# A change to a kernel

A Trainium2 kernel in raw Bass. Each change is traced through the code before it is run; then its result is given, and at the end why.

## The inputs

From the reference program:

~~~python
D_MODEL = 1024
BATCH = 1
SEQ = 1024
DEPTH = 2
GRID_W = 64
CTX_LEN = 256
Q_BLOCK = 128
ROPE_BASE = 10000.0
RMS_EPS = 1e-6
LN_EPS = 1e-5
MLA_HEADS = 8
MLA_Q_LORA = 384
MLA_KV_LORA = 256
MLA_NOPE = 64
MLA_ROPE = 32
MLA_V = 64
MLA_QK = MLA_NOPE + MLA_ROPE
MLA_SCALE = MLA_QK ** -0.5
HEAD_DIM = 64
GQA_HEADS = 8
GQA_KV_HEADS = 2
GQA_GROUP = GQA_HEADS // GQA_KV_HEADS
GQA_SCALE = HEAD_DIM ** -0.5
MIX_WIDTH = MLA_HEADS * MLA_V + GQA_HEADS * HEAD_DIM
IN_SPLITS = (MLA_Q_LORA,
             MLA_Q_LORA + MLA_KV_LORA,
             MLA_Q_LORA + MLA_KV_LORA + MLA_ROPE,
             MLA_Q_LORA + MLA_KV_LORA + MLA_ROPE + GQA_HEADS * HEAD_DIM,
             MLA_Q_LORA + MLA_KV_LORA + MLA_ROPE + (GQA_HEADS + GQA_KV_HEADS) * HEAD_DIM)
IN_COLS = MLA_Q_LORA + MLA_KV_LORA + MLA_ROPE + (GQA_HEADS + 2 * GQA_KV_HEADS) * HEAD_DIM
N_GROUPS = 4
EXPERTS_PER_GROUP = 8
N_EXPERTS = N_GROUPS * EXPERTS_PER_GROUP
TOP_K = 2
D_FF_EXPERT = 512
MOE_BLOCK = 128
def setup_inputs(seed: int = 0) -> dict:
    key = jax.random.key(seed)
    ks = jax.random.split(key, 26)
    f32 = jnp.float32
    L, D = DEPTH, D_MODEL
    def nrm(k, shape, scale):
        return jax.random.normal(k, shape, f32) * scale
    return {
        "x": nrm(ks[0], (BATCH, SEQ, D), 1.0),
        "c": nrm(ks[1], (BATCH, D), 1.0),
        "ctx": nrm(ks[2], (BATCH, CTX_LEN, D), 1.0),
        "c_ctx": nrm(ks[3], (D,), 1.0),
        "w_ada": nrm(ks[4], (L, D, 6 * D), D ** -0.5),
        "b_ada": nrm(ks[5], (L, 6 * D), 0.02),
        "w_in": nrm(ks[6], (L, D, IN_COLS), D ** -0.5),
        "g_q_a": 1.0 + nrm(ks[7], (L, MLA_Q_LORA), 0.02),
        "w_q_b": nrm(ks[8], (L, MLA_Q_LORA, MLA_HEADS * MLA_QK), MLA_Q_LORA ** -0.5),
        "g_kv_a": 1.0 + nrm(ks[9], (L, MLA_KV_LORA), 0.02),
        "w_kv_b": nrm(ks[10], (L, MLA_KV_LORA, MLA_HEADS * (MLA_NOPE + MLA_V)), MLA_KV_LORA ** -0.5),
        "g_gqa_q": 1.0 + nrm(ks[11], (L, HEAD_DIM), 0.02),
        "g_gqa_k": 1.0 + nrm(ks[12], (L, HEAD_DIM), 0.02),
        "w_o": nrm(ks[13], (L, MIX_WIDTH, D), MIX_WIDTH ** -0.5 * BETA),
        "ln1_g": 1.0 + nrm(ks[14], (L, D), 0.02),
        "ln1_b": nrm(ks[15], (L, D), 0.02),
        "w_router_grp": nrm(ks[16], (L, D, N_GROUPS), D ** -0.5),
        "b_router_grp": nrm(ks[17], (L, N_GROUPS), 0.01),
        "w_router_exp": nrm(ks[18], (L, D, N_EXPERTS), D ** -0.5),
        "b_router_exp": nrm(ks[19], (L, N_EXPERTS), 0.01),
        "w_gate": nrm(ks[20], (L, N_EXPERTS, D, D_FF_EXPERT), D ** -0.5),
        "w_up": nrm(ks[21], (L, N_EXPERTS, D, D_FF_EXPERT), D ** -0.5),
        "w_down": nrm(ks[22], (L, N_EXPERTS, D_FF_EXPERT, D), D_FF_EXPERT ** -0.5 * BETA),
        "ln2_g": 1.0 + nrm(ks[23], (L, D), 0.02),
        "ln2_b": nrm(ks[24], (L, D), 0.02),
    }
def setup_inputs(seed=0):
    import zlib
    import numpy as np
    out = dict(_drawn_inputs(seed))
    spreads = {}
    factors = {'ctx': 4.284,
     'g_q_a': 8.0,
     'g_kv_a': 8.0,
     'g_gqa_q': 8.0,
     'g_gqa_k': 8.0,
     'b_router_grp': 8.0,
     'b_router_exp': 6.266}
    for name, (base, spread) in spreads.items():
        noise = np.random.default_rng([zlib.crc32(name.encode()), seed]).standard_normal(out[name].shape)
        drawn = base * np.exp(spread * noise) if base else spread * noise
        out[name] = __import__('jax').numpy.asarray(drawn.astype(out[name].dtype))
    for name, factor in factors.items():
        out[name] = (out[name] * factor).astype(out[name].dtype)
    return out
~~~

## The kernel

This version passes the check below. Parts that the changes do not touch are left out, as marked.

~~~python
import numpy as np
import concourse.bass as bass
from concourse import mybir
from contextlib import ExitStack, contextmanager
F32 = mybir.dt.float32
I32 = mybir.dt.int32
F32R = mybir.dt.float32r
ALU = mybir.AluOpType
ACT = mybir.ActivationFunctionType
AX = mybir.AxisListType
P = 128
D = 1024
SEQ = 1024
CTX = 256
DEPTH = 2
KC = D // P
CT = CTX // P
LT = SEQ // P
NT = CT + LT
# ... lines 20 to 23 left out
H_MLA, QLORA, KVLORA, NOPE, ROPE, VD = 8, 384, 256, 64, 32, 64
QK = NOPE + ROPE
MLA_SCALE = QK ** -0.5
H_GQA, H_KV, HD = 8, 2, 64
# ... lines 28 to 33 left out
Z_ALL = Z_V + H_KV * HD
# ... lines 35 to 42 left out
NJ = NB + NB % 2 + 2
FAR = 1 << 20
class Chain:
    def __init__(self, eng, sem):
        self.eng, self.sem, self.base, self.n = eng, sem, 0, 0
    def start(self, base):
        self.base, self.n = base, 0
    def step(self, ins):
        ins.then_inc(self.sem, 1)
        self.n += 1
        return self.base + self.n
    def link(self, ins):
        self.eng.wait_ge(self.sem, self.step(ins) + 1)
# ... lines 56 to 66 left out
def projections(nc, A, S, C, R, layer):
    last_layer = layer == DEPTH - 1
    first_layer = layer == 0
    ZW = Z_ALL // 3
    with ExitStack() as cx:
# ... lines 72 to 74 left out
        def sem(name, start=1):
            return new_semaphore(f"{name}{layer}", start)
        w_in = sb("w_in", [P, KC, Z_ALL])
        w_q = sb("w_q", [P, QLORA // P, H_MLA * QK])
        w_kv = sb("w_kv", [P, KVLORA // P, H_MLA * (NOPE + VD)])
        g_col = sb("g_col", [P, 5])
        g_row = sb("g_row", [P, G_ALL, HD])
        mod = sb("mod", [P, 2, 2, KC])
        modt = sb("modt", [P, NT, 2, KC])
        xt = sb("xt", [P, D])
        hT = sb("hT", [P, KC, P])
# ... lines 86 to 101 left out
        qT = [sb(f"qT{n}", [QK, H_MLA, P], F32R) for n in range(2)]
        kT = [sb(f"kT{n}", [QK, H_MLA, P], F32R) for n in range(2)]
        gqT = sb("gqT", [P, H_GQA, P], F32R)
        gkT = sb("gkT", [P, 2 * H_KV, P], F32R)
# ... lines 106 to 111 left out
        if first_layer:
            ad_w = sb("ad_w", [P, AD_BUF, AD_K, AD_N])
            ad_row = sb("ad_row", [P, AD_STEPS, AD_Q])
            ad_c = sb("ad_c", [P, 2, KC])
            ad_silu = sb("ad_silu", [P, KC, 32])
# ... lines 117 to 120 left out
            mod_turned, mod_taken, ad_stored = sem("mod_turned"), sem("mod_taken"), sem("ad_stored")
        else:
            cy = sb("cy", [P, TOPK, D])
            cbc = sb("cbc", [P, 4, D])
            cx_in = sb("cx_in", [P, D])
            cv = sb("cv", [P, D])
            cu = sb("cu", [P, D])
            cn = sb("cn", [P, D])
            cstats = sb("cstats", [P, 2, 6])
            cmv = sb("cmv", [P, 2])
            cveps = sb("cveps", [P, 1])
            crstd = sb("crstd", [P, 1])
# ... lines 133 to 142 stand in the diff
        z_act, norm_in, norm_out, qa_ready = sem("z_act"), sem("norm_in"), sem("norm_out"), sem("qa_ready")
        up_full, up_act, up_dve = sem("up_full"), sem("up_act"), sem("up_dve")
        modt_ready, q_stored, eps_added = sem("modt_ready"), sem("q_stored"), sem("eps_added")
        g_hi, t_loaded = sem("g_hi"), sem("t_loaded")
        dve_step, act_step, pool_step = sem("dve_step"), sem("act_step"), sem("pool_step")
        block = cx.enter_context(nc.Block())
        PRE, A2, B1 = 8, 5, 16
        TG = 12
        NST = 7
        NPREP = 64 if first_layer else 128
        def ad_piece(step, q):
            at = step * AD_N
            w = A["w_ada"][at // (6 * D)].rearrange("(p a) n -> p a n", a=KC)
# ... lines 156 to 188 stand in the diff
            def gather(t):
                pool.dma_start(cy[:, :, :], S["y_s"].rearrange("(t p k) n -> t p k n", p=P, k=TOPK)[t]).then_inc(y_loaded, 16)
            def spread(t):
                pool.wait_ge(mv_ready, t + 2)
                nc.gpsimd.tensor_tensor(cveps[:, :], cmv[:, 1:2], C["eps"][:, 15:16], ALU.add).then_inc(c_veps, 1)
                pool.wait_ge(c_veps, t + 2)
                nc.gpsimd.tensor_tensor(crstd[:, :], cveps[:, :], C["mhalf"][:, 0:1], ALU.pow).then_inc(c_scaled, 1)
                pool.wait_ge(c_scaled, t + 2)
                nc.gpsimd.tensor_scalar(cshift[:, :], cmv[:, 0:1], crstd[:, 0:1], -1.0, ALU.mult, ALU.mult).then_inc(c_rstd, 1)
            def finish(t):
                pool.wait_ge(c_normed, t + 2)
                nc.gpsimd.tensor_tensor(cn[:, :], cn[:, :], cbc[:, 2, :], ALU.mult).then_inc(c_gained, 1)
# ... lines 201 to 204 left out
                nc.gpsimd.tensor_tensor(xt[:, :], cn[:, :], cbc[:, 3, :], ALU.add).then_inc(x_ready, 1)
            if not first_layer:
                gather(0)
            if first_layer:
# ... lines 209 to 213 left out
                bias = A["b_ada"].rearrange("l n -> (l n)").rearrange("(i j n) -> j i n", j=4, n=AD_Q)
                for j in range(4):
                    pool.dma_start(ad_row[32 * j:32 * j + 2, :, :], bias[j].partition_broadcast(2)).then_inc(ad_bias, 16)
# ... lines 217 to 219 left out
            with nc.allow_non_contiguous_dma(reason="a few thousand column entries"):
                if not first_layer:
                    for s in range(2):
                        for n, part in enumerate((0, 1)):
                            o = layer * 6 * D + part * D
                            pool.dma_start(mod[:, s, n, :], S["ada"][s, o:o + D].rearrange("(a p) -> p a", p=P)).then_inc(prep, 16)
                pool.dma_start(g_col[:, 0:3], A["g_q_a"][layer].rearrange("(a p) -> p a", p=P)).then_inc(prep, 16)
                pool.dma_start(g_col[:, 3:5], A["g_kv_a"][layer].rearrange("(a p) -> p a", p=P)).then_inc(prep, 16)
            pool.dma_start(r_a[:, 0, :], A["g_gqa_q"][layer].partition_broadcast(P)).then_inc(prep, 16)
            pool.dma_start(r_a[:, 1, :], A["g_gqa_k"][layer].partition_broadcast(P)).then_inc(prep, 16)
            def norm(t):
                pool.wait_ge(norm_in, t + 2)
                pool.wait_ge(act_step, 2 * t + 3)
                nc.gpsimd.tensor_tensor(ms[:, :], ms[:, :], C["eps"][:, 0:2 + G_ALL], ALU.add).then_inc(eps_added, 1)
# ... lines 234 to 240 stand in the diff
                    spread(t)
                    finish(t)
                pool.wait_ge(y_used, 4)
                gather(3)
                spread(2)
                for t in range(1, NT):
                    norm(t - 1)
                    if t + 1 < NT:
                        finish(t + 1)
                    if t + 2 < NT:
                        pool.wait_ge(y_used, t + 4)
# ... lines 252 to 255 left out
            else:
                def ad_load(step):
                    for q in range(AD_BUF):
                        pool.wait_ge(ad_used, AD_BUF * (step - 1) + q + 2)
                        pool.dma_start(ad_w[:, q], ad_piece(step, q)).then_inc(ad_full[q], 16)
# ... lines 261 to 266 left out
        def _(act):
            def part_a1(t, g):
                act.wait_ge(t_full, g + 2)
                act.wait_ge(z_full, 3 * t + 1)
                for k in range(4):
                    ins = nc.scalar.activation(hT[:, k, :], tp[0][:, k, :], ACT.Identity,
                                               bias=modt[:, bass.ds(t, 1), 0, k:k + 1].rearrange("p a b -> p (a b)"),
                                               scale=modt[:, bass.ds(t, 1), 1, k:k + 1].rearrange("p a b -> p (a b)"))
                ins.then_inc(freed[0], 1)
            def load_x(t):
                if first_layer:
                    src = A["ctx"][0] if isinstance(t, int) and t < CT else A["x"][0]
                    at = t if isinstance(t, int) and t < CT else t - CT
                else:
                    src, at = S["x_s"], t
                act.dma_start(xt[:, :], src.rearrange("(t p) n -> t p n", p=P)[bass.ds(at, 1)]
                              .rearrange("a p n -> p (a n)")).then_inc(x_loaded, 16)
            def load_old(t):
                act.wait_ge(c_used, t + 1)
                act.dma_start(cx_in[:, :], S["x_s"].rearrange("(t p) n -> t p n", p=P)[bass.ds(t, 1)]
                              .rearrange("a p n -> p (a n)")).then_inc(old_x, 16)
            def first_y(t):
                act.wait_ge(y_loaded, 16 * (t + 1))
                act.wait_ge(y_used, t + 1)
                nc.scalar.activation(cv[:, :], cy[:, 0, :], ACT.Copy,
                                     scale=R["wt"][:, 0, bass.ds(t, 1)]).then_inc(y_first, 1)
# ... lines 293 to 296 left out
            def store_x(t):
                act.wait_ge(x_ready, t + 2)
                act.dma_start(S["x_s"].rearrange("(t p) n -> t p n", p=P)[bass.ds(t, 1)]
                              .rearrange("a p n -> p (a n)"), xt[:, :]).then_inc(x_stored, 16)
            def part_a2(t):
                act.wait_ge(z_full, 3 * t + 2)
                nc.scalar.activation(z[:, 0:ZW], zp[:, 0, 0:ZW], ACT.Copy).then_inc(z_act, 1)
# ... lines 304 to 311 left out
                nc.scalar.activation(qa[:, 0:3, :].rearrange("p a n -> p (a n)"), z[:, 0:QLORA], ACT.Copy,
                                     scale=rstd[:, 0:1])
                nc.scalar.activation(qa[:, 3:5, :].rearrange("p a n -> p (a n)"), z[:, QLORA:Z_KR], ACT.Copy,
                                     scale=rstd[:, 1:2]).then_inc(qa_ready, 1)
            def part_b1(t, g):
                act.wait_ge(t_full, g + 4)
                act.wait_ge(up_full, 4 * t + 1)
                nc.scalar.activation(qaT[:, 0:3, :], tp[0][:, 0:3, :], ACT.Copy).then_inc(freed[0], 1)
                for n in range(2):
                    act.wait_ge(up_full, 4 * t + n + 2)
                    nc.scalar.activation(q_tok[:, 4 * n:4 * n + 4, :], up[:, n, 0:4 * QK].rearrange("p (h d) -> p h d", h=4),
                                         ACT.Copy, scale=MLA_SCALE).then_inc(up_act, 1)
                act.wait_ge(up_full, 4 * t + 4)
                kv = up[:, 0, :].rearrange("p (h d) -> p h d", h=4)
                nc.scalar.activation(k_tok[:, 0:4, 0:NOPE], kv[:, :, 0:NOPE], ACT.Copy)
                act.wait_ge(q_stored, 16 * NST * t + 1)
                nc.scalar.activation(v[:, 0:4 * VD].rearrange("p (h d) -> p h d", h=4),
                                     kv[:, :, NOPE:NOPE + VD], ACT.Copy).then_inc(up_act, 1)
                act.wait_ge(dve_step, PRE + A2 + 6 + t * (A2 + B1) + 1)
                nc.scalar.activation(gq2[:, :, 0, :], g_tok[:, 0:H_GQA, :], ACT.Copy)
                nc.scalar.activation(gk2[:, 0, :, :, :], g_tok[:, H_GQA:G_ALL, :].unsqueeze(2).to_broadcast([P, H_KV, 2, HD]),
                                     ACT.Copy).then_inc(g_hi, 1)
            def part_b2(t, g):
                act.wait_ge(q_stored, 16 * NST * t + 1)
                for n, dst in enumerate((kT, kT, qT, qT)):
                    act.wait_ge(t_full, g + 5 + n + 1)
                    h0 = 4 * (n % 2)
                    nc.scalar.activation(dst[0][:, h0:h0 + 4, :], tp[n % 2][0:QK, :, :], ACT.Copy).then_inc(hi_done, 1)
                act.wait_ge(t_full, g + 10)
                nc.scalar.activation(gqT[:, 0:4, :], tp[0][:, :, :], ACT.Copy).then_inc(freed[0], 1)
                act.wait_ge(t_full, g + 12)
                nc.scalar.activation(gkT[:, 0:2, :], tp[0][:, 0:2, :], ACT.Copy).then_inc(freed[0], 1)
            if first_layer:
                with nc.allow_non_contiguous_dma(reason="two vectors in columns"):
                    act.dma_start(ad_c[:, 0, :], A["c_ctx"].rearrange("(p a) -> p a", a=KC)).then_inc(ad_small, 16)
                    act.dma_start(ad_c[:, 1, :], A["c"][0].rearrange("(p a) -> p a", a=KC)).then_inc(ad_small, 16)
            if first_layer:
                load_x(0)
# ... lines 350 to 374 stand in the diff
                load_x(1)
            else:
                for t in (1, 2):
                    first_y(t)
                    load_old(t + 1)
                    normed(t)
            def tile(t, ahead=True, load=True):
                g = 2 + TG * (t - 1)
                part_a1(t, g)
                if first_layer:
                    if load:
# ... lines 386 to 393 left out
                if not first_layer and load:
                    load_old(t + 3)
                part_b2(t - 1, g)
                if not first_layer and ahead:
                    normed(t + 2)
            if first_layer:
# ... lines 400 to 411 left out
            if not first_layer:
                act.wait_ge(x_stored, 16 * NT + 1)
        @block.vector
        def _(dve):
            ch = Chain(dve, dve_step)
            def turn(dst, src, heads, half, table, tile):
                w = 4 * half
                cos = table[:, bass.ds(tile, 1), 0, :].to_broadcast([P, heads, w])
                sin = table[:, bass.ds(tile, 1), 1, :].to_broadcast([P, heads, w])
                a, b = r_a[:, 0:heads, 0:w], r_b[:, 0:heads, 0:w]
                ch.step(nc.vector.tensor_tensor(a, src, cos, ALU.mult))
                for part in range(2):
                    for h in range(2):
                        o, i = part * 2 * half + h * half, part * 2 * half + (1 - h) * half
                        last = ch.step(nc.vector.tensor_tensor(b[:, :, o:o + half], src[:, :, i:i + half],
                                                               sin[:, :, o:o + half], ALU.mult))
                dve.wait_ge(dve_step, last + 1)
                ch.link(nc.vector.tensor_tensor(dst, a, b, ALU.add))
            def part_a1(t, g):
                dve.wait_ge(t_full, g + 3)
                dve.wait_ge(z_full, 3 * t + 1)
                for k in range(4, KC):
                    ins = nc.vector.tensor_scalar(hT[:, k, :], tp[1][:, k - 4, :],
                                                  modt[:, bass.ds(t, 1), 1, k:k + 1].rearrange("p a b -> p (a b)"),
                                                  modt[:, bass.ds(t, 1), 0, k:k + 1].rearrange("p a b -> p (a b)"),
                                                  ALU.mult, ALU.add)
                ins.then_inc(freed[1], 1)
            def part_b1(t, g, later=None):
                dve.wait_ge(t_full, g + 5)
                dve.wait_ge(up_full, 4 * t + 1)
                nc.vector.tensor_copy(qaT[:, 3:5, :], tp[1][:, 0:2, :]).then_inc(freed[1], 1)
# ... lines 443 to 445 left out
                dve.wait_ge(up_act, 3 * t + 3)
# ... lines 447 to 451 left out
                dve.wait_ge(q_stored, 16 * NST * t + 1)
                nc.vector.tensor_copy(v[:, 4 * VD:8 * VD].rearrange("p (h d) -> p h d", h=4),
                                      kv[:, :, NOPE:NOPE + VD]).then_inc(up_dve, 1)
                ch.step(nc.vector.tensor_copy(v[:, 8 * VD:10 * VD], vg[:, :]))
                dve.wait_ge(g_hi, t + 2)
# ... lines 457 to 461 left out
                if later is not None:
                    spread_of(later)
            def part_a2(t, later=None):
                for n in (1, 2):
                    dve.wait_ge(z_full, 3 * t + n + 2)
                    nc.vector.tensor_copy(z[:, n * ZW:(n + 1) * ZW], zp[:, n, 0:ZW]).then_inc(z_out, 1)
# ... lines 468 to 470 left out
                nc.vector.tensor_reduce(ms[:, 2:2 + G_ALL], sq[:, :, :], AX.X, ALU.add).then_inc(norm_in, 1)
                ch.step(nc.vector.tensor_copy(vg[:, :], z[:, Z_V:Z_ALL]))
                ch.step(nc.vector.tensor_copy(q_tok[:, H_MLA, NOPE:QK], z[:, Z_KR:Z_G]))
                if later is not None:
                    weigh(later)
                dve.wait_ge(norm_out, t + 2)
                ch.link(nc.vector.tensor_tensor(gn[:, :, :], zg,
                                                rstd[:, 2:2 + G_ALL].unsqueeze(2).to_broadcast([P, G_ALL, HD]), ALU.mult))
                ch.link(nc.vector.tensor_tensor(gn[:, :, :], gn[:, :, :], g_row[:, :, :], ALU.mult))
            def part_b2(t, g):
                dve.wait_ge(q_stored, 16 * NST * t + 1)
                for n, dst in enumerate((kT, kT, qT, qT)):
                    h0 = 4 * (n % 2)
                    dve.wait_ge(hi_done, 4 * t + n + 2)
                    nc.vector.tensor_tensor(dst[1][:, h0:h0 + 4, :], tp[n % 2][0:QK, :, :],
                                            dst[0][:, h0:h0 + 4, :].bitcast(F32), ALU.subtract).then_inc(freed[n % 2], 1)
                dve.wait_ge(t_full, g + 11)
                nc.vector.tensor_copy(gqT[:, 4:8, :], tp[1][:, :, :]).then_inc(freed[1], 1)
                dve.wait_ge(t_full, g + 13)
                nc.vector.tensor_copy(gkT[:, 2:4, :], tp[1][:, 0:2, :]).then_inc(freed[1], 1)
            def weigh(t):
                dve.wait_ge(y_first, t + 2)
                dve.wait_ge(c_normed, t + 1)
                nc.vector.scalar_tensor_tensor(cu[:, :], cy[:, 1, :], R["wt"][:, 1, bass.ds(t, 1)], cv[:, :], ALU.mult, ALU.add).then_inc(y_used, 1)
            def gated(t):
                dve.wait_ge(y_used, t + 2)
                gate = 0 if isinstance(t, int) and t < CT else 1
                nc.vector.tensor_tensor(cu[:, :], cu[:, :], cbc[:, gate, :], ALU.mult).then_inc(c_step, 1)
            def spread_of(t):
                dve.wait_ge(c_step, 3 * t + 2)
                dve.wait_ge(old_x, 16 * (t + 1))
                nc.vector.scalar_tensor_tensor(cu[:, :], cx_in[:, :], ALPHA, cu[:, :], ALU.mult, ALU.add).then_inc(c_used, 1)
                dve.wait_ge(c_used, t + 2)
                for n in range(2):
                    nc.vector.bn_stats(cstats[:, n, :], cu[:, n * 512:(n + 1) * 512]).then_inc(c_step, 1)
                dve.wait_ge(c_step, 3 * t + 4)
                nc.vector.memset(cfill[:, :], 0.0)
                nc.vector.bn_aggr(cmv[:, :], cstats[:, :, :]).then_inc(mv_ready, 1)
            def ad_take(step):
                if not first_layer:
                    return
                dve.wait_ge(ad_used, AD_BUF * (step + 1) + 1)
                row = ad_row[:, bass.ds(step, 1), :].rearrange("p a n -> p (a n)")
                nc.vector.tensor_tensor(row, adp[:, 0:AD_Q], row, ALU.add).then_inc(ad_out, 1)
            if first_layer:
                dve.wait_ge(ad_bias, 64)
                ad_take(0)
                ad_take(1)
                dve.wait_ge(mod_turned, 2)
                for s in range(2):
                    for n in range(2):
# ... lines 522 to 552 stand in the diff
                part_a1(t, g)
                part_a2(t - 1, t + 2 if ahead else None)
                assert ch.n == A2
                ad_take(t + 2)
                part_b1(t - 1, g, t + 2 if ahead else None)
                assert ch.n == A2 + B1
                part_b2(t - 1, g)
            if first_layer:
                with dve.Fori(1, NT) as t:
                    tile(t, False)
            else:
                with dve.Fori(1, NT - 2) as t:
# ... lines 565 to 567 left out
            ch.start(PRE + (NT - 1) * (A2 + B1))
# ... lines 569 to 572 left out
        def _(pe):
            ident = C["ident"]
            def bank_free(b, n):
                pe.wait_ge(freed[b], n + 1)
            def part_x(t, taken):
                if first_layer:
                    pe.wait_ge(x_loaded, 16 * (t + 1) + 1)
                else:
                    pe.wait_ge(x_ready, t + 2)
                for b in range(2):
                    bank_free(b, taken)
                    for k in range(4):
                        ins = nc.tensor.transpose(tp[b][:, k, :], xt[:, bass.ts(4 * b + k, P)], ident[:, :])
# ... lines 586 to 595 left out
            def part_z(t, n, taken=None, chunks=range(KC)):
# ... lines 597 to 604 left out
                for k in chunks:
                    ins = nc.tensor.matmul(zp[:, n, 0:ZW], hT[:, k, :], w_in[:, k, n * ZW:(n + 1) * ZW],
                                           start=(k == 0), stop=(k == KC - 1))
                if KC - 1 in chunks:
# ... lines 609 to 612 left out
            def part_up(t, taken):
                bank_free(0, taken + 1)
                HW = 4 * QK
                for n in range(2):
                    if n == 0:
                        pe.wait_ge(up_act, 3 * t + 1)
                        pe.wait_ge(up_dve, t + 1)
                    for k in range(3):
                        ins = nc.tensor.matmul(up[:, n, 0:HW], qaT[:, k, :], w_q[:, k, n * HW:(n + 1) * HW],
# ... lines 622 to 624 left out
                for n in range(2):
                    pe.wait_ge(up_act, 3 * t + n + 2)
                    for k in range(2):
                        ins = nc.tensor.matmul(up[:, n, :], qaT[:, 3 + k, :], w_kv[:, k, n * 512:(n + 1) * 512],
                                               start=(k == 0), stop=(k == 1))
                    ins.then_inc(up_full, 1)
            def part_heads(t, taken, between=None):
                pe.wait_ge(dve_step, PRE + A2 + B1 + t * (A2 + B1) + 1)
                pe.wait_ge(up_act, 3 * t + 4)
                pe.wait_ge(up_dve, t + 2)
                gg = gq2[:, :, :, :].bitcast(F32).rearrange("p h a d -> p (h a d)")
                kk = gk2[:, :, :, :, :].bitcast(F32).rearrange("p a h b d -> p (a h b d)")
                groups([[(k_tok[:, h, :], QK) for h in range(4)], [(k_tok[:, h, :], QK) for h in range(4, 8)],
                           [(q_tok[:, h, :], QK) for h in range(4)], [(q_tok[:, h, :], QK) for h in range(4, 8)],
                           [(gg[:, bass.ts(j, P)], P) for j in range(4)], [(gg[:, bass.ts(j, P)], P) for j in range(4, 8)],
                           [(kk[:, bass.ts(j, P)], P) for j in range(2)], [(kk[:, bass.ts(j, P)], P) for j in range(2, 4)]], taken, between)
            def part_ad(step):
                if not first_layer:
                    return
                pe.wait_ge(ad_out, step + 1)
                for q in range(AD_BUF):
                    pe.wait_ge(ad_full[q], 16 * (step + 1))
                    for k in range(q * AD_K, (q + 1) * AD_K):
                        for j in range(4):
                            ins = nc.tensor.matmul(adp[32 * j:32 * j + 32, 0:AD_Q], ad_silu[:, k, :],
                                                   ad_w[:, q, k % AD_K, j * AD_Q:(j + 1) * AD_Q],
                                                   start=(k == 0), stop=(k == KC - 1))
                    ins.then_inc(ad_used, 1)
            if first_layer:
                pe.wait_ge(silu_done, 2)
                part_ad(0)
                part_ad(1)
                pe.wait_ge(ad_out, 3)
                for n in range(2):
# ... lines 659 to 670 stand in the diff
                part_ad(t + 2)
                part_z(t, 0, taken)
                part_b1(t - 1, taken + 1)
                part_up(t - 1, taken + 1)
                part_z(t, 1)
                part_heads(t - 1, taken + 2, lambda k: part_z(t, 2, chunks=[k]))
            taken = 1 + 6 * (NT - 1)
            part_b1(NT - 1, taken)
            part_up(NT - 1, taken)
            part_heads(NT - 1, taken + 1)
def attention(nc, S, C, layer):
    G0 = H_MLA // 2
    first_layer = layer < DEPTH - 1
    U = []
    for pair in range(HEADS // 2):
        if first_layer:
            U.append((pair, 0, CT, CT))
        for half in range(2):
            U.append((pair, CT + half * LT // 2, LT // 2, NT))
# ... lines 690 to 695 left out
    def ahead(u, k):
# ... lines 697 to 699 left out
        if k < 6 and n + 1 < len(LATENT):
            return [(LATENT[n + 1], k + 2)] + ([(u + 1, k - 2)] if k >= 2 and U[u + 1][3] == CT else [])
# ... lines 702 to 704 left out
    def turned(u, k):
# ... lines 706 to 708 left out
        if k == 6 and n + 1 < len(LATENT):
            return ([u + 1] if U[u + 1][3] == CT else []) + [LATENT[n + 1]]
        return []
    early = [0, 1] if first_layer else [0]
# ... lines 713 to 731 left out
    with ExitStack() as cx:
# ... lines 733 to 735 left out
        def sem(n):
            return new_semaphore(f"at_{n}{layer}", 0)
# ... lines 738 to 767 left out
        def _(sp):
# ... lines 769 to 782 left out
            def load_k(pair):
                for x in range(2):
                    sp.dma_start(km[0:QK, pair % 2, x].bitcast(F32), S["k_mla"][x, :, 2 * pair:2 * pair + 2, :]).then_inc(k_loaded[pair % 2], 16)
# ... lines 786 to 792 left out
            def store(u):
                pair, t0, na, kb, nq = place(u)
                sp.wait_ge(ot_ready, u + 1)
                sp.dma_start(S["o_s"][t0:t0 + na, :, pair, :].rearrange("a p n -> p a n"), ot[:, u % 2, 0:na, :]).then_inc(o_stored[u % 2], 16)
# ... lines 797 to 803 left out
            sp.dma_start(kg[:, :, :].bitcast(F32), S["k_gqa"][:, 0:H_KV, :]).then_inc(g_loaded, 16)
            sp.dma_start(kl[0:HD, :, :].bitcast(F32), S["k_gqa"][0:HD, H_KV:2 * H_KV, :]).then_inc(g_loaded, 16)
# ... lines 806 to 926 left out
        def _(act):
# ... lines 928 to 936 left out
            def take_values(u):
# ... lines 938 to 941 left out
                nc.scalar.activation(raw[:, u % 2, 0:nq], op[:, 0:nq], ACT.Copy).then_inc(op_taken, 1)
            def take_sums(u):
                nq = U[u][2] * P
                act.wait_ge(r_full, u + 1)
                nc.scalar.activation(den[:, u % 2, 0:nq], op[:, 0:nq], ACT.Copy).then_inc(den_taken, 1)
            def take_row(v):
# ... lines 948 to 952 left out
                nc.scalar.activation(nmT[0:2 * na, n % 2, :], sc[0:2 * na, 1280:1408], ACT.Copy).then_inc(nm_out, 1)
            ones = C["ones"][:, 0:1]
            for s in range(2):
                nc.scalar.activation(km[QK:QK + 1, s, 0].rearrange("p h n -> p (h n)"),
                                     ones[QK:QK + 1, :].to_broadcast([1, 2 * NT * P]), ACT.Copy).then_inc(ones_set, 1)
            nc.scalar.activation(kl[HD:HD + 1, :, :].rearrange("p h n -> p (h n)"),
                                 ones[HD:HD + 1, :].to_broadcast([1, H_KV * NT * P]), ACT.Copy).then_inc(ones_set, 1)
# ... lines 960 to 973 left out
        def _(dve):
# ... lines 975 to 978 left out
            def accumulate(u, k):
# ... lines 980 to 990 left out
                nc.vector.tensor_tensor(out, before, pt[:, j % PT, :, 0:nq], ALU.add).then_inc(acc_done, 1)
# ... lines 992 to 1032 left out
def pool_rstd(nc, pool, C, mv, veps, rstd, mv_ready, eps_done, rstd_ready, t):
    pool.wait_ge(mv_ready, t + 2)
    nc.gpsimd.tensor_tensor(veps[:, :], mv[:, 1:2], C["eps"][:, 15:16], ALU.add).then_inc(eps_done, 1)
    pool.wait_ge(eps_done, t + 2)
    nc.gpsimd.tensor_tensor(rstd[:, :], veps[:, :], C["mhalf"][:, 0:1], ALU.pow).then_inc(rstd_ready, 1)
def mix_and_route(nc, A, S, C, LG, layer):
# ... lines 1039 to 1044 left out
    with ExitStack() as cx:
# ... lines 1046 to 1048 left out
        def sem(n, start=1):
            return new_semaphore(f"mr_{n}_{name}", start)
# ... lines 1051 to 1071 left out
        w_loaded, v_loaded, o_loaded, x_loaded = sem("w_loaded"), sem("v_loaded", 0), sem("o_loaded"), sem("x_loaded")
# ... lines 1073 to 1083 left out
        def _(sp):
            def load(t):
                sp.dma_start(ot[:, :, :], S["o_s"][bass.ds(t + first, 1)].rearrange("a p c n -> p (a c) n")).then_inc(o_loaded, 16)
            load(0)
            sp.dma_start(w_o[:, :, :], A["w_o"][layer].rearrange("(a p) n -> p a n", p=P)).then_inc(w_loaded, 16)
# ... lines 1089 to 1092 left out
        def _(pool):
            for stream in streams:
                for n, part in enumerate((2, 3, 4)):
                    c0 = layer * 6 * D + part * D
                    pool.dma_start(bc[:, stream, n, :], S["ada"][stream, c0:c0 + D].partition_broadcast(P)).then_inc(v_loaded, 16)
            pool.dma_start(ln[:, 0, :], A["ln1_g"][layer].partition_broadcast(P)).then_inc(v_loaded, 16)
            pool.dma_start(ln[:, 1, :], A["ln1_b"][layer].partition_broadcast(P)).then_inc(v_loaded, 16)
            pool.dma_start(w_r[:, :, 0:NGRP], A["w_router_grp"][layer].rearrange("(p a) n -> p a n", a=KC)).then_inc(v_loaded, 16)
            pool.dma_start(w_r[:, :, NGRP:NR], A["w_router_exp"][layer].rearrange("(p a) n -> p a n", a=KC)).then_inc(v_loaded, 16)
            pool.dma_start(b_r[:, 0:NGRP], A["b_router_grp"][layer].partition_broadcast(P)).then_inc(v_loaded, 16)
            pool.dma_start(b_r[:, NGRP:NR], A["b_router_exp"][layer].partition_broadcast(P)).then_inc(v_loaded, 16)
# ... lines 1104 to 1106 left out
        def _(act):
            def take_o(t):
                act.wait_ge(o_loaded, 16 * (t + 1) + 1)
                act.wait_ge(mix_full, 2 * t + 1)
                nc.scalar.activation(oT[:, :, :], ot[:, :, :], ACT.Copy).then_inc(o_taken, 1)
            def take_h(t):
                act.wait_ge(t_full, 2 * t + 2)
                nc.scalar.activation(hT[:, 0:4, :], tp[0][:, :, :], ACT.Copy).then_inc(t_act, 1)
            def load_x(t):
# ... lines 1116 to 1120 left out
                act.dma_start(xt[:, :], src).then_inc(x_loaded, 16)
            def store(t):
                act.wait_ge(x1_ready, t + 2)
                act.dma_start(row(S["x_s"], t), x1[:, :]).then_inc(out_stored, 16)
                act.wait_ge(h_ready, t + 2)
                act.dma_start(row(S["h_s"], t), h[:, :]).then_inc(out_stored, 16)
# ... lines 1127 to 1142 left out
        def _(pe):
# ... lines 1144 to 1166 left out
            pe.wait_ge(w_loaded, 17)
# ... lines 1168 to 1175 left out
        def _(dve):
# ... lines 1177 to 1180 left out
            def norm(t, stream):
# ... lines 1182 to 1187 left out
                dve.wait_ge(x_loaded, 16 * (t + 1) + 1)
# ... lines 1189 to 1199 left out
                nc.vector.tensor_tensor(h[:, :].rearrange("p (a q) -> p q a", a=KC), hs[:, :].rearrange("p (q a) -> p q a", a=KC),
                                        bc[:, stream, 1, :].rearrange("p (q a) -> p q a", a=KC), ALU.add).then_inc(h_ready, 1)
# ... lines 1202 to 1221 left out
def routing(nc, S, C, R, layer):
# ... lines 1223 to 1226 left out
    with ExitStack() as cx:
# ... lines 1228 to 1230 left out
        def sem(n, start=1):
            return new_semaphore(f"rt_{n}{layer}", start)
# ... lines 1233 to 1248 left out
        before = sb("before", [P, nt + 1, NE])
# ... lines 1250 to 1267 left out
        step, shifted, exps = sem("step"), sem("shifted"), sem("exps")
# ... lines 1269 to 1294 left out
        def _(dve):
# ... lines 1296 to 1327 left out
            V.tensor_tensor(before[:, nt, :], before[:, nt - 1, :], cnt[:, nt - 1, :], ALU.add).then_inc(cnt_ready, 1)
# ... lines 1329 to 1367 left out
            V.tensor_tensor(in_step[:, :, :, :], in_step[:, :, :, :],
                            T["row"][:, :, t0:NT].unsqueeze(3).to_broadcast([P, TOPK, nt, nj]), ALU.mult).then_inc(slots_ready, 1)
# ... lines 1370 to 1386 left out
def experts(nc, A, S, C, R, layer):
# ... lines 1388 to 1393 left out
    with ExitStack() as cx:
# ... lines 1395 to 1397 left out
        def sem(n, start=1):
            return new_semaphore(f"ex_{n}{layer}", start)
# ... lines 1400 to 1417 left out
        x_loaded = [sem(f"x_loaded{u}", 0) for u in range(2)]
# ... lines 1419 to 1428 left out
        def _(pool):
            def rows_in(u, b):
                pool.indirect_dma_start(xb[:, u, :], None, S["h_s"][:, :], bass.IndirectOffsetOnAxis(R["src"][:, b:b + 1], 0),
                                        bounds_check=NT * P - 1, oob_is_err=False).then_inc(x_loaded[u], 16)
# ... lines 1433 to 1457 left out
        def _(sp):
            n = filled(sp)
            for b in range(nb):
                u = b % 2
                with sp.If(b < n):
                    for p in range(PIECES):
                        sp.wait_ge(raw_full[u][p], 16 * (b // 2 + 2))
                    sp.wait_ge(x_loaded[u], 16 * (b // 2 + 2))
# ... lines 1466 to 1468 left out
        def _(pe):
            def turn_x(u, loads, k):
                if k == 0:
                    pe.wait_ge(x_loaded[u], 16 * loads)
# ... lines 1473 to 1531 left out
        def _(act):
            def take_x(b, k):
                act.wait_ge(x_turned, 2 * b + k + 2)
                nc.scalar.activation(xh[:, 4 * k:4 * k + 4, :], tx[k][:, :, :], ACT.Copy).then_inc(xh_done, 1)
            def high(u, p, loads, used):
# ... lines 1537 to 1540 left out
                nc.scalar.activation(wh[:, q], wr[:, u, p], ACT.Copy).then_inc(hi_done, 1)
            def take_h(b, k):
                act.wait_ge(h_turned, 2 * b + k + 2)
                nc.scalar.activation(hh[:, 2 * k:2 * k + 2, :], th[k][:, 0:2, :], ACT.Copy).then_inc(hh_done, 1)
            def out(b, u, m):
                act.wait_ge(y_full, 2 * b + m + 2)
                nc.scalar.activation(y[:, u, m * 512:(m + 1) * 512], yp[:, m * 512:(m + 1) * 512], ACT.Copy).then_inc(y_out, 1)
# ... lines 1548 to 1613 left out
def combine(nc, A, S, C, R, layer, out):
# ... lines 1615 to 1617 left out
    with ExitStack() as cx:
# ... lines 1619 to 1621 left out
        def sem(n, start=1):
            return new_semaphore(f"cb_{n}{layer}", start)
# ... lines 1624 to 1633 left out
        gathered, w_loaded, x_loaded = [sem(f"gathered{t}", 0) for t in range(nt)], sem("w_loaded"), sem("x_loaded")
# ... lines 1635 to 1643 left out
        def _(sp):
# ... lines 1645 to 1647 left out
            sp.dma_start(bc[:, 0, :], S["ada"][0, c0:c0 + D].partition_broadcast(P)).then_inc(w_loaded, 16)
            sp.dma_start(bc[:, 1, :], S["ada"][1, c0:c0 + D].partition_broadcast(P)).then_inc(w_loaded, 16)
            sp.dma_start(bc[:, 2, :], A["ln2_g"][layer].partition_broadcast(P)).then_inc(w_loaded, 16)
            sp.dma_start(bc[:, 3, :], A["ln2_b"][layer].partition_broadcast(P)).then_inc(w_loaded, 16)
# ... lines 1652 to 1655 left out
            with sp.Fori(0, nt) as t:
                sp.wait_ge(x_used, t + 1)
                sp.dma_start(xt[:, :], xs[bass.ds(t + t0, 1)].rearrange("a p n -> p (a n)")).then_inc(x_loaded, 16)
                sp.wait_ge(x2_ready, t + 2)
                sp.dma_start(dst[bass.ds(t, 1)].rearrange("a p n -> p (a n)"), x2[:, :]).then_inc(out_stored, 16)
            sp.wait_ge(out_stored, 16 * nt + 1)
        @block.vector
        def _(dve):
            ch = Chain(dve, steps)
            dve.wait_ge(w_loaded, 65)
            for gate, first, n in ((0, 0, CT), (1, CT, LT)):
# ... lines 1667 to 1669 left out
                for i in range(n):
# ... lines 1671 to 1679 left out
                    dve.wait_ge(x_loaded, 16 * (t + 1) + 1)
                    nc.vector.scalar_tensor_tensor(u[:, :], xt[:, :], ALPHA, u[:, :], ALU.mult, ALU.add).then_inc(x_used, 1)
# ... lines 1682 to 1691 left out
def backbone(nc, A, consts, out, stop=None):
    S = {}
    def dram(name, shape):
        S[name] = nc.dram_tensor(name, shape, F32, kind="Internal").ap()
# ... lines 1696 to 1723 left out
        for layer in range(DEPTH):
# ... lines 1725 to 1742 left out
def constants():
# ... lines 1744 to 1753 left out
    step = np.arange(NJ)
# ... lines 1755 to 1778 left out
def kernel(**inputs):
# ... lines 1780 to 1782 left out
    arrays, A, consts = {}, {}, {}
    for name in _INS:
        a = np.ascontiguousarray(inputs[name])
        arrays[f"in_{name}"] = a
        A[name] = nc.dram_tensor(f"in_{name}", a.shape, mybir.dt.from_np(a.dtype), kind="ExternalInput").ap()
    for name, a in constants().items():
        arrays[f"const_{name}"] = a
        consts[name] = nc.dram_tensor(f"const_{name}", a.shape, F32, kind="ExternalInput").ap()
# ... lines 1791 to 1794 left out
~~~

## The check

Each version is built for the chip and then run in the instruction-level simulator with its race detector on. The run must end, and the outputs must be finite and agree with the reference within bounds. A version can fail by a data race, a semaphore race, a deadlock, NaN or inf, wrong values, a read of memory that it has not written, or a refusal by the build. The simulator fills memory that was never written with NaN and refuses most reads of bytes that still belong to an earlier tile.

## Change 1, to the kernel above

~~~diff
--- before.py
+++ after.py
@@ -133,10 +133,11 @@
             cshift = sb("cshift", [P, 1])
             cfill = sb("cfill", [P, 1])
             y_loaded, rows_loaded, old_x = sem("y_loaded", 0), sem("rows_loaded", 0), sem("old_x", 0)
+            gate_loaded = sem("gate_loaded", 0)
             y_first, y_used, c_step, mv_ready = sem("y_first"), sem("y_used"), sem("c_step"), sem("mv_ready")
             c_rstd, c_normed, c_gained, x_ready, x_stored = sem("c_rstd"), sem("c_normed"), sem("c_gained"), sem("x_ready"), sem("x_stored")
             c_veps, c_scaled, c_used = sem("c_veps"), sem("c_scaled"), sem("c_used")
-        w_loaded, x_loaded = sem("w_loaded"), sem("x_loaded")
+        w_loaded, x_loaded, z_loaded = sem("w_loaded"), sem("x_loaded"), [sem(f"z_loaded{n}", 0) for n in range(3)]
         prep = sem("prep", 0)
         t_full, freed, hi_done = sem("t_full"), [sem("freed0"), sem("freed1")], sem("hi_done")
         z_full, z_out = sem("z_full"), sem("z_out")
@@ -156,33 +157,62 @@
             return w[:, q * AD_K:(q + 1) * AD_K, at % (6 * D):at % (6 * D) + AD_N]
         @block.sync
         def _(sp):
-            def store(t, ends=0):
-                for b in range(2):
-                    sp.wait_ge(freed[b], 1 + 6 * t + 6 - ends + 1)
-                for n in range(2):
-                    sp.dma_start(S["q_mla"][bass.ds(t, 1), n].rearrange("a p h n -> p (a h) n"),
-                                 qT[n][:, :, :].bitcast(F32)).then_inc(q_stored, 16)
-                    sp.dma_start(S["k_mla"][n, :, :, bass.ds(t * P, P)], kT[n][:, :, :].bitcast(F32)).then_inc(q_stored, 16)
-                sp.dma_start(S["q_gqa"][bass.ds(t, 1)].rearrange("a p h n -> p (a h) n"), gqT[:, :, :].bitcast(F32)).then_inc(q_stored, 16)
-                sp.dma_start(S["k_gqa"][:, :, bass.ds(t * P, P)], gkT[:, :, :].bitcast(F32)).then_inc(q_stored, 16)
+            def put_v(t):
                 sp.dma_start(S["v_s"].rearrange("(t p) n -> t p n", p=P)[bass.ds(t, 1)]
                              .rearrange("a p n -> p (a n)"), v[:, :]).then_inc(q_stored, 16)
+            def put_k(t, n):
+                sp.dma_start(S["k_mla"][n, :, :, bass.ds(t * P, P)], kT[n][:, :, :].bitcast(F32)).then_inc(q_stored, 16)
+            def put_q(t, n):
+                sp.dma_start(S["q_mla"][bass.ds(t, 1), n].rearrange("a p h n -> p (a h) n"),
+                             qT[n][:, :, :].bitcast(F32)).then_inc(q_stored, 16)
+            def put_gq(t):
+                sp.dma_start(S["q_gqa"][bass.ds(t, 1)].rearrange("a p h n -> p (a h) n"), gqT[:, :, :].bitcast(F32)).then_inc(q_stored, 16)
+            def put_gk(t):
+                sp.dma_start(S["k_gqa"][:, :, bass.ds(t * P, P)], gkT[:, :, :].bitcast(F32)).then_inc(q_stored, 16)
+            def store(t):
+                for b in range(2):
+                    sp.wait_ge(freed[b], 1 + 6 * t + 6 + 1)
+                for n in range(2):
+                    put_q(t, n)
+                    put_k(t, n)
+                put_gq(t)
+                put_gk(t)
+                put_v(t)
+            def store_last(t):
+                def both(n):
+                    for b in range(2):
+                        sp.wait_ge(freed[b], 6 * t + 2 + n)
+                sp.wait_ge(up_act, 3 * t + 4)
+                sp.wait_ge(up_dve, t + 2)
+                sp.wait_ge(dve_step, PRE + (A2 + B1) * (t + 1) + 1)
+                put_v(t)
+                both(2)
+                for n in range(2):
+                    put_k(t, n)
+                both(3)
+                for n in range(2):
+                    put_q(t, n)
+                both(4)
+                put_gq(t)
+                both(5)
+                put_gk(t)
             w = A["w_in"][layer].rearrange("(a p) n -> p a n", p=P)
+            for n in range(3):
+                sp.dma_start(w_in[:, :, n * ZW:(n + 1) * ZW], w[:, :, n * ZW:(n + 1) * ZW]).then_inc(z_loaded[n], 16)
+            sp.dma_start(w_q[:, :, :], A["w_q_b"][layer].rearrange("(a p) n -> p a n", p=P)).then_inc(w_loaded, 16)
+            sp.dma_start(w_kv[:, :, :], A["w_kv_b"][layer].rearrange("(a p) n -> p a n", p=P)).then_inc(w_loaded, 16)
             sp.dma_start(rope_mla[:, :, :, :], C["dram"]["rope_mla"]).then_inc(t_loaded, 16)
             sp.dma_start(rope_gqa[:, :, :, :], C["dram"]["rope_gqa"]).then_inc(t_loaded, 16)
-            sp.dma_start(w_in[:, :, :], w).then_inc(w_loaded, 16)
-            sp.dma_start(w_q[:, :, :], A["w_q_b"][layer].rearrange("(a p) n -> p a n", p=P)).then_inc(w_loaded, 16)
-            sp.dma_start(w_kv[:, :, :], A["w_kv_b"][layer].rearrange("(a p) n -> p a n", p=P)).then_inc(w_loaded, 16)
             store(0)
             with sp.Fori(2, NT) as t:
                 store(t - 1)
-            store(NT - 1, 1)
             if first_layer:
                 sp.wait_ge(ad_out, AD_STEPS + 1)
                 ada = S["ada"].rearrange("s (i j n) -> s i j n", j=4, n=AD_Q)
                 for j in range(4):
                     sp.dma_start(ada[:, :, j, :], ad_row[32 * j:32 * j + 2, :, :]).then_inc(ad_stored, 16)
                 sp.wait_ge(ad_stored, 65)
+            store_last(NT - 1)
             sp.wait_ge(q_stored, 16 * NST * NT + 1)
         @block.gpsimd
         def _(pool):
@@ -234,7 +264,7 @@
                 pool.wait_ge(eps_added, t + 2)
                 nc.gpsimd.tensor_tensor(rstd[:, :], ms[:, :], C["mhalf"][:, 0:2 + G_ALL], ALU.pow).then_inc(norm_out, 1)
             if not first_layer:
-                pool.wait_ge(rows_loaded, 64)
+                pool.wait_ge(rows_loaded, 32)
                 for t in range(2):
                     pool.wait_ge(y_used, t + 2)
                     gather(t + 1)
@@ -350,25 +380,24 @@
             else:
                 load_old(0)
                 o = (layer - 1) * 6 * D + 5 * D
-                act.dma_start(cbc[:, 0, :], S["ada"][0, o:o + D].partition_broadcast(P)).then_inc(rows_loaded, 16)
-                act.dma_start(cbc[:, 1, :], S["ada"][1, o:o + D].partition_broadcast(P)).then_inc(rows_loaded, 16)
+                act.dma_start(cbc[:, 0, :], S["ada"][0, o:o + D].partition_broadcast(P)).then_inc(gate_loaded, 16)
                 act.dma_start(cbc[:, 2, :], A["ln2_g"][layer - 1].partition_broadcast(P)).then_inc(rows_loaded, 16)
                 act.dma_start(cbc[:, 3, :], A["ln2_b"][layer - 1].partition_broadcast(P)).then_inc(rows_loaded, 16)
+                act.dma_start(cbc[:, 1, :], S["ada"][1, o:o + D].partition_broadcast(P)).then_inc(gate_loaded, 16)
             if first_layer:
                 act.wait_ge(ad_small, 33)
                 act.wait_ge(ad_clear, 2)
                 nc.scalar.activation(ad_silu[:, :, 0:2].rearrange("p a s -> p s a"), ad_c[:, :, :], ACT.Silu).then_inc(silu_done, 1)
                 act.wait_ge(mod_taken, 2)
             else:
-                act.wait_ge(prep, NPREP)
-            nc.scalar.activation(modt[:, 0:CT], mod[:, 0:1].to_broadcast([P, CT, 2, KC]), ACT.Copy)
-            nc.scalar.activation(modt[:, CT:NT], mod[:, 1:2].to_broadcast([P, LT, 2, KC]), ACT.Copy).then_inc(modt_ready, 1)
-            if not first_layer:
                 first_y(0)
                 load_old(1)
                 normed(0)
                 store_x(0)
-            act.wait_ge(dve_step, PRE + 1)
+                act.wait_ge(prep, NPREP)
+            nc.scalar.activation(modt[:, 0:CT], mod[:, 0:1].to_broadcast([P, CT, 2, KC]), ACT.Copy)
+            nc.scalar.activation(modt[:, CT:NT], mod[:, 1:2].to_broadcast([P, LT, 2, KC]), ACT.Copy).then_inc(modt_ready, 1)
+            act.wait_ge(dve_step, 2)
             part_a1(0, 0)
             if first_layer:
                 act.wait_ge(t_full, 3)
@@ -522,31 +551,35 @@
                         ins = nc.vector.tensor_copy(mod[:, s, n, :].rearrange("p (j m) -> p j m", m=2),
                                                     tp[0][:, 2 * n:2 * n + 2, :].rearrange("p m (j s) -> p j m s", j=4)[:, :, :, s])
                 ins.then_inc(mod_taken, 1)
+            if not first_layer:
+                dve.wait_ge(gate_loaded, 32)
+                weigh(0)
+                gated(0)
+                spread_of(0)
             dve.wait_ge(prep, NPREP)
             dve.wait_ge(modt_ready, 2)
             ch.step(nc.vector.tensor_scalar(modt[:, :, 1, :], modt[:, :, 1, :], 1.0, None, ALU.add))
             ch.step(nc.vector.tensor_scalar(g_row[:, 0:H_GQA, :], r_a[:, 0:1, :].to_broadcast([P, H_GQA, HD]),
                                             GQA_SCALE, None, ALU.mult))
             ch.step(nc.vector.tensor_copy(g_row[:, H_GQA:G_ALL, :], r_a[:, 1:2, :].to_broadcast([P, H_KV, HD])))
+            dve.wait_ge(dve_step, 2)
+            part_a1(0, 0)
+            ad_take(2)
             if not first_layer:
-                dve.wait_ge(rows_loaded, 64)
-                weigh(0)
-                gated(0)
-                spread_of(0)
-            dve.wait_ge(w_loaded, 49)
+                weigh(1)
+                gated(1)
+                spread_of(1)
+            dve.wait_ge(w_loaded, 33)
             dve.wait_ge(t_loaded, 33)
             for k in range(3):
                 ch.step(nc.vector.tensor_scalar(w_q[:, k, :], w_q[:, k, :], g_col[:, k:k + 1], None, ALU.mult))
             for k in range(2):
                 ch.step(nc.vector.tensor_scalar(w_kv[:, k, :], w_kv[:, k, :], g_col[:, 3 + k:4 + k], None, ALU.mult))
             assert ch.n == PRE
-            part_a1(0, 0)
-            ad_take(2)
             if not first_layer:
-                for t in (1, 2):
-                    weigh(t)
-                    gated(t)
-                    spread_of(t)
+                weigh(2)
+                gated(2)
+                spread_of(2)
             def tile(t, ahead):
                 g = 2 + TG * (t - 1)
                 ch.start((t - 1) * (A2 + B1) + PRE)
@@ -659,12 +692,13 @@
                     for m in range(2):
                         ins = nc.tensor.transpose(tp[0][:, 2 * n + m, :], ad_row[:, n, m * P:(m + 1) * P], ident[:, :])
                 ins.then_inc(mod_turned, 1)
-            pe.wait_ge(dve_step, PRE + 1)
-            pe.wait_ge(w_loaded, 49)
+                pe.wait_ge(mod_taken, 2)
             part_x(0, 0)
             part_ad(2)
             for n in range(3):
+                pe.wait_ge(z_loaded[n], 16)
                 part_z(0, n, 0 if n == 0 else None)
+            pe.wait_ge(dve_step, PRE + 1)
             with pe.Fori(1, NT) as t:
                 taken = 1 + 6 * (t - 1)
                 part_x(t, taken)
~~~

### Trace

1. The diff, hunk by hunk.
   - Semaphores: adds `gate_loaded` (start 0, layer 1 only) and `z_loaded[0..2]` (start 0).
   - SP: `store` is split into `put_*` helpers. `store_last` replaces `store(NT-1, 1)` and follows the `ada` store. `w_in` loads as three column slices before the rope tables.
   - Pool: `rows_loaded` threshold 64 becomes 32.
   - Act: the `cbc` gate rows signal `gate_loaded`. Layer 1's first combine tile comes before the `modt` copies. `dve_step` threshold `PRE + 1` becomes 2.
   - DVE: combine tile 0 comes before `prep`, `part_a1(0, 0)` before the weight scaling, tile 1 before it and tile 2 after. `w_loaded` 49 becomes 33.
   - PE: `mod_taken` wait added; `w_loaded` wait removed; per-slice waits added; the `PRE + 1` wait moves after `part_z(0, n)`.

2. `w_in` slices. Z_ALL = 384+256+32+512+128+128 = 1440, so ZW = 480 and three slices cover columns 0..1439. Each run is 480 contiguous fp32 values. `part_z` reads `w_in[:, k, n*ZW:(n+1)*ZW]`, exactly slice n. `pe.wait_ge(z_loaded[n], 16)` needs the full count of a semaphore that starts at 0 and has one DMA, so no partial completion passes. Later tiles follow on the same PE stream.

3. `w_loaded` starts at 1 and now has two DMAs, giving 33. `dve.wait_ge(w_loaded, 33)` is the full count. Could PE read `w_q` or `w_kv` early? Their reader on PE is `part_up`, inside the Fori and once after it, behind `pe.wait_ge(dve_step, PRE + 1)`, which means all eight preparation steps are complete.

4. Chain count. The steps are `modt` add (1), two `g_row` (3), three `w_q` (6), two `w_kv` (8). PRE = 8 and `assert ch.n == PRE` holds; `part_a1`, `weigh`, `gated` and `spread_of` make no chain steps. `dve_step` starts at 1, so value 2 means the `modt` add has finished. Vector is strict FIFO and is this semaphore's only incrementer, so a later step cannot supply the 2. Act reads `modt` after it, and DVE waits on it too before its own `part_a1`, which a same-engine read-after-write needs.

5. What else did act's old `PRE + 1` wait cover? The printed act code reads `qaT`, `up`, `g_tok` and `z` later, each behind its own wait, and never `w_q`, `w_kv` or `g_row`.

6. PSUM `tp[0]` in layer 0. The mod transposes write it and DVE copies it out, signalling `mod_taken`. PE used to be held off by the dve_step wait. Now `pe.wait_ge(mod_taken, 2)` stands inside `if first_layer`, and 1 + 1 = 2, so `part_x(0, 0)` starts after the read. `tp[1]` has no earlier printed user here. In layer 1 `mod_taken` does not exist and is not named.

7. Layer 0 progress.
   - PE: `part_x(0)` needs `x_loaded` 17, from act's `load_x(0)` issued earlier. `part_ad(2)` needs `ad_out` 3, already reached.
   - DVE: `part_a1(0, 0)` needs t_full 3, supplied by `part_x`; `ad_take(2)` needs `part_ad(2)`. PE asks nothing of that DVE work before `part_ad(2)`. No cycle appears.
   - The bodies of `part_z` are partly left out; its `hT` inputs come from `part_a1` on both engines, which now run without the weights.

8. Layer 1, tile 0. DVE waits gate_loaded 32, both gate rows from zero. `weigh(0)` needs y_first 2; act reaches `first_y(0)` after DMA issues only, and y_loaded 16 comes from pool's `gather(0)`. `gated(0)` waits y_used 2. `spread_of(0)` needs old_x 16 (`load_old(0)`), then raises c_used to 2 and mv_ready to 2. Act's `load_old(1)` waits c_used 2. Pool waits rows_loaded 32, the ln2 rows it reads as `cbc[:, 2]` and `cbc[:, 3]`, then y_used 2, `gather(1)`, `spread(0)`, `finish(0)`. `finish(0)` needs c_normed 2 from act's `normed(0)`, and its x_ready 2 lets `store_x(0)` go.

9. Does moving `modt` behind `store_x(0)` close a circle? DVE waits modt_ready only after `spread_of(0)`, and pool issued every `prep` DMA (8 x 16 = 128) before its first combine wait. Neither `finish(0)` nor `normed(0)` shows a need for `modt`. The bodies of `normed` and part of `finish` are left out; their printed signals agree with this order.

10. Tiles 1 and 2. DVE's `part_a1(0, 0)` needs t_full 3; PE's `part_x(0)` needs x_ready 2, available. `weigh(1)` waits y_first 3 and c_normed 2; act gives `first_y(1)` after its own `part_a1` with y_loaded 32. `spread_of(1)` has old_x 32 and raises c_used to 3 for `load_old(2)`. `weigh(2)` follows the weights, whose SP loads wait on nothing. It waits y_first 4 and c_normed 3, so `cu` is not overwritten before `normed(1)` read it. `cmv` has the same guard: `normed(1)` follows pool's `spread(1)`. PE's PRE + 1 wait needs only work before `weigh(2)`.

11. `store_last(9)`, `put_v`. up_act 31 = 1 + 3*10, covering act's `v[:, 0:4*VD]`. up_dve 11 covers the next half. dve_step 8 + 210 + 1 = 219 is the final chain total and covers the `vg` copy. All three pieces of `v` are complete.

12. Freed counts. After the last loop trip each bank's value is 1 + 55 = 56 = 6t+2. `part_b1(9)` makes 57, then the `kT` groups 58, `qT` 59, `gqT` 60, `gkT` 61. `both(2..5)` waits 58, 59, 60, 61. For kT and qT, DVE waits `hi_done` before its subtract signals freed, so act's high half is covered. Could act's freed[0] increment for gqT stand in for a DVE one? PE's transpose into that bank waits for the earlier free, so the order is forced.

13. q_stored. `put_v(9)` may increment while `part_b2(9)` waits for 16*7*9+1 = 1009. Can it stand in for a missing increment of `store(8)`? Act and DVE each waited for 1009 in `part_b1(9)` before the signals that release `put_v(9)`, so 1009 was already reached in full. The final wait is 1121 = 1 + 70*16.

14. `ada` before `store_last`. `ad_out` reaches AD_STEPS + 1 through `ad_take(t + 2)` in the loop's last trip, which needs stores only up to tile 6, already issued by SP. The `ad_stored` 65 wait is retained. The value of AD_STEPS is left out, but two layers' 12288 columns against NT = 10 trips plus two early steps fit 12 steps.

15. Weighing. No printed line leaves a buffer unguarded or closes a cycle. The riskiest new access is PE's early `part_x(0, 0)` into `tp[0]`, closed by `pe.wait_ge(mod_taken, 2)`; next is the early `put_v`, closed by the three waits of step 11. Residual doubt lies in the hidden bodies of `finish`, `normed` and `new_semaphore`. The forecast is that the version passes.

Verdict before the run: it passes the check (chance of passing: 87 in 100).

### Result

The version failed with a semaphore race.

~~~text
SemaphoreRace: Activation (I-360) waits for semaphore $139 dve_step0 >= 2, which can be met by SP (I-99) (incremented it to 1), DVE (I-619) (incremented it to 2) and also by DVE (I-619) (incremented it to 2), DVE (I-620) (incremented it to 3), DVE (I-621) (incremented it to 4): on hardware the wait may pass after either.
~~~

## Trying a fix

In layer 0, Activation's `act.wait_ge(dve_step, 2)` counts SP's initial 1 and the `modt` add I-619. I-620 and I-621, the two `g_row` steps, raise the same semaphore to 3 and 4, with no wait between them and I-619. Vector's own `dve.wait_ge(dve_step, 2)` stands only after all three. These two increments are ordered neither after Activation's wait nor after SP's initial 1, which that wait counts, so one of them could supply the 2 while `modt` is unfinished. Step 4 took Vector for the only incrementer and left out SP's initial 1. The change from `PRE + 1` to 2 set this off, since the old wait needed all eight steps. A repair can order the later steps behind both increments that the wait counts, SP's initial 1 and I-619. `ch.link` on the add does so, keeps the early start and makes Vector's later wait redundant; raising the threshold would delay `part_a1`.

~~~diff
--- before.py
+++ after.py
@@ -559,9 +559,8 @@
             dve.wait_ge(prep, NPREP)
             dve.wait_ge(modt_ready, 2)
-            ch.step(nc.vector.tensor_scalar(modt[:, :, 1, :], modt[:, :, 1, :], 1.0, None, ALU.add))
+            ch.link(nc.vector.tensor_scalar(modt[:, :, 1, :], modt[:, :, 1, :], 1.0, None, ALU.add))
             ch.step(nc.vector.tensor_scalar(g_row[:, 0:H_GQA, :], r_a[:, 0:1, :].to_broadcast([P, H_GQA, HD]),
                                             GQA_SCALE, None, ALU.mult))
             ch.step(nc.vector.tensor_copy(g_row[:, H_GQA:G_ALL, :], r_a[:, 1:2, :].to_broadcast([P, H_KV, HD])))
-            dve.wait_ge(dve_step, 2)
             part_a1(0, 0)
             ad_take(2)
~~~

`link` waits for base 0 + step 1 + 1 = 2, so both `g_row` steps and all five weight steps follow the increment that Activation counts. It still makes one step, so `ch.n == PRE` holds, and it guards Vector's read of `modt`. It waits only on an instruction already issued, so no cycle arises. PE's 9 is complete before `part_x(1)` releases further chain steps. The remaining risk is a second fault in left-out bodies, such as `finish` or `normed`, that this one hid. Chance of passing: 85 in 100.

The patched version passed the check.

The run confirms that the semaphore race is gone; the patched version was not run on a chip. The patch cures the ordering fault, keeps the early start and gives up issuing the first `g_row` step before the add completes. "could supply the 2 while `modt` is unfinished" goes beyond the message: I-619 stands in both of its sets. Removing Vector's later wait was not tested alone.

## Why change 1 failed

For a wait for at least a count, an increment that the wait did not count is safe when it is ordered after the wait, or after the increments that the wait counted. Before the change the wait named the last step of the preparation run, and the next chain step lay behind PE's work on the `hT` that Activation's `part_a1` writes.

On a chip the failing order looks harmless. Both of the message's sets contain I-619. The Trainium skill's PSUM page calls the VectorE queue strict FIFO and has engine-attached increments fire on completion, so 2, 3 or 4 all imply a finished `modt` add. Only the checker objects (chip not run).

The trace in hindsight. Step 4 reached the right line and said "Vector is strict FIFO and is this semaphore's only incrementer, so a later step cannot supply the 2." The in-order queue speaks for the data, but Vector is not the only incrementer: SP's initial 1 counts too, and the two `g_row` steps are not ordered after it. Whether the uncounted increments are ordered by a wait was not asked.

The printed code showed the answer: two more `ch.step` calls follow the add before any wait, while `link`, `turn` and the old `PRE + 1` wait all name the newest step of their run. The same step accepted DVE's own `dve.wait_ge(dve_step, 2)`, which has the same shape; the patched version drops it.

Step 15 then ranked `part_x(0, 0)` and `put_v` as riskiest and left the lowered threshold out. Step 12 holds: `freed` is waited for at 58 while later increments follow, but PE's wait for the earlier free orders them. Step 5 lists `qaT` among what Activation reads, but the printed Activation lines only write it; nothing turned on that. Step 14 miscounted on the way to a right total: `Fori(1, NT)` makes nine trips, and `ad_take(0)`, `ad_take(1)` and `ad_take(2)` are three early steps, so twelve is 9 + 3 and not ten trips plus two.

To carry over. For any wait for at least a count on a semaphore that a second engine also raises (here SP's initial 1), and above all where a change lowers its threshold, check whether it names an increment in the middle of a run that the producer issues without a wait between; a safe course then, even where in-order completion makes the data safe, is to order the later increments after the wait itself or after all the increments that it counts, the second engine's included, or to give the signal its own semaphore.
